# A change to a kernel

A Trainium2 kernel in raw Bass. Each change is traced through the code before it is run; then its result is given, and at the end why.

## The inputs

From the reference program:

~~~python
D_MODEL = 1024
BATCH = 1
SEQ = 128
DEPTH = 1
DEC_BATCH = 1
DEC_SEQ = 512
PAST_LEN = 128
GRID_W = 64
POOL_WIDTH = 512
POOL_GROUPS = 4
POOL_GROUP_DIM = POOL_WIDTH // POOL_GROUPS
POOL_WINDOWS = (2, 4, 8, 16)
N_RET_HEADS = 4
RET_DK = 128
RET_DV = 256
RET_QK_WIDTH = N_RET_HEADS * RET_DK
RET_V_WIDTH = N_RET_HEADS * RET_DV
IN_WIDTH = POOL_WIDTH + 2 * RET_QK_WIDTH + 2 * RET_V_WIDTH
RET_CHUNK = 128
N_BRANCHES = 2
N_EXPERTS = 16
EXPERT_FF = 2816
EC_CAPACITY_FACTOR = 2
ROPE_BASE = 10000.0
EPS = 1e-6
kernel_name = "hybrid_pool_retention_ec_moe_diffusion_step"
_drawn_inputs = setup_inputs
def setup_inputs(seed: int = 0) -> dict:
    key = jax.random.key(seed)
    ks = jax.random.split(key, 26)
    f32 = jnp.float32
    nrm = lambda k, shape, s: jax.random.normal(k, shape, f32) * s
    gamma0 = 1.0 - 2.0 ** (-5.0 - np.arange(N_RET_HEADS, dtype=np.float32))
    decay_init = jnp.asarray(np.log(-np.log(gamma0)).astype(np.float32))
    return {
        "x_prompt": nrm(ks[0], (BATCH, SEQ, D_MODEL), 1.0),
        "x_sample": nrm(ks[1], (DEC_BATCH, DEC_SEQ, D_MODEL), 1.0),
        "c": nrm(ks[2], (DEC_BATCH, D_MODEL), 1.0),
        "state_ret": nrm(ks[3], (DEC_BATCH, DEPTH, 2, N_RET_HEADS, RET_DK, RET_DV), 1.0),
        "c_ctx": nrm(ks[4], (D_MODEL,), 1.0),
        "w_ada": nrm(ks[5], (DEPTH, D_MODEL, 6 * D_MODEL), 0.5 * D_MODEL ** -0.5),
        "b_ada": nrm(ks[6], (DEPTH, 6 * D_MODEL), 0.02),
        "norm1_g": 1.0 + nrm(ks[7], (DEPTH, D_MODEL), 0.02),
        "w_in": nrm(ks[8], (DEPTH, D_MODEL, IN_WIDTH), D_MODEL ** -0.5),
        "w_pool": nrm(ks[9], (DEPTH, POOL_GROUPS, POOL_GROUP_DIM, POOL_GROUP_DIM), POOL_GROUP_DIM ** -0.5),
        "pool_scale": 1.0 + nrm(ks[10], (DEPTH, POOL_WIDTH), 0.02),
        "w_pool_out": nrm(ks[11], (DEPTH, POOL_WIDTH, D_MODEL), POOL_WIDTH ** -0.5),
        "ret_decay": decay_init[None, None, :] + nrm(ks[12], (DEPTH, 2, N_RET_HEADS), 0.05),
        "ret_gn_g": 1.0 + nrm(ks[13], (DEPTH, RET_V_WIDTH), 0.02),
        "w_ret_out": nrm(ks[14], (DEPTH, RET_V_WIDTH, D_MODEL), RET_V_WIDTH ** -0.5),
        "w_branch_gate": nrm(ks[15], (DEPTH, D_MODEL, N_BRANCHES * D_MODEL), D_MODEL ** -0.5),
        "b_branch_gate": nrm(ks[16], (DEPTH, N_BRANCHES * D_MODEL), 0.02),
        "w_out": nrm(ks[17], (DEPTH, D_MODEL, D_MODEL), D_MODEL ** -0.5),
        "norm2_g": 1.0 + nrm(ks[18], (DEPTH, D_MODEL), 0.02),
        "w_router": nrm(ks[19], (DEPTH, D_MODEL, N_EXPERTS), D_MODEL ** -0.5),
        "w_exp_gate": nrm(ks[20], (DEPTH, N_EXPERTS, D_MODEL, EXPERT_FF), D_MODEL ** -0.5),
        "w_exp_up": nrm(ks[21], (DEPTH, N_EXPERTS, D_MODEL, EXPERT_FF), D_MODEL ** -0.5),
        "w_exp_down": nrm(ks[22], (DEPTH, N_EXPERTS, EXPERT_FF, D_MODEL), EXPERT_FF ** -0.5),
        "final_norm_g": 1.0 + nrm(ks[23], (D_MODEL,), 0.02),
    }
def setup_inputs(seed=0):
    import zlib
    import numpy as np
    out = dict(_drawn_inputs(seed))
    spreads = {}
    factors = {'pool_scale': 8.0,
     'ret_gn_g': 8.0,
     'b_branch_gate': 8.0,
     'norm2_g': 8.0,
     'final_norm_g': 2.907}
    for name, (base, spread) in spreads.items():
        noise = np.random.default_rng([zlib.crc32(name.encode()), seed]).standard_normal(out[name].shape)
        drawn = base * np.exp(spread * noise) if base else spread * noise
        out[name] = __import__('jax').numpy.asarray(drawn.astype(out[name].dtype))
    for name, factor in factors.items():
        out[name] = (out[name] * factor).astype(out[name].dtype)
    return out
~~~

## The kernel

This version passes the check below. Parts that the changes do not touch are left out, as marked.

~~~python
import numpy as np
import concourse.bass as bass
from concourse import mybir
from contextlib import ExitStack
F32 = mybir.dt.float32
F32R = mybir.dt.float32r
I32 = mybir.dt.int32
U32 = mybir.dt.uint32
ALU = mybir.AluOpType
ACT = mybir.ActivationFunctionType
AX = mybir.AxisListType
P = 128
D = 1024
KT = D // P
L_S, L_P = 512, 128
NS = L_S // P
NT = NS + 1
T = L_S + L_P
# ... lines 19 to 24 left out
NE = 16
FF = 2816
C_S, C_P = 2 * L_S // NE, 2 * L_P // NE
# ... lines 28 to 41 left out
FH = FF // 2
Q = P // 4
NX = 3
FC = FH // 4
# ... lines 46 to 52 stand in the diff
UP_BANK = (5, 6, 7)
FN = FC // 2
STEP = (("g", 0), ("d", 0), ("g", 1), ("d", 1), ("g", 2), ("d", 2), ("d", 3), ("g", 3), ("u", 0), ("u", 1), ("u", 2), ("u", 3))
POS = {piece: t for t, piece in enumerate(STEP)}
# ... lines 57 to 61 left out
AHEAD = 6
SPARE_END = L_P + Q - C_P
# ... lines 64 to 132 left out
    for kind in ("q", "k"):
# ... lines 134 to 157 left out
    for kind in ("q", "k"):
# ... lines 159 to 164 left out
    for lt in ORDER:
# ... lines 166 to 173 left out
class Plan:
    def __init__(self, units, banks):
        self.at = {u: i for i, (u, _) in enumerate(units)}
# ... lines 177 to 179 left out
    def bank(self, u):
# ... lines 181 to 199 left out
def build(nc, x_prompt, x_sample, c, state_ret, c_ctx, w_ada, b_ada, norm1_g, w_in, w_pool, pool_scale,
# ... lines 201 to 203 left out
    with ctx:
        base = 16512
        def at(name, offset, shape, dt=F32):
            return nc.alloc_sbuf_tensor_at(name, shape, dt, offset=base + offset)
        A, X, CC, RT, HT, M0 = 0, 45056, 65536, 116736, 141312, 174080
# ... lines 209 to 258 left out
        small = misc("small", [P, 64])
        wr_sb = misc("wr_sb", [P, KT, NE])
        wp_sb = misc("wp_sb", [P, 4, P])
        dead = place[0]
# ... lines 263 to 284 left out
        ring = [at(f"ring{i}", o, [P, PIECE]) for i, o in enumerate(
# ... lines 286 to 302 left out
        top_v = at("top_v", dead + 30816, [NE, NX * Q])
        top_i = at("top_i", dead + 31200, [NE, CAP], U32)
        top_f = at("top_f", dead + 31584, [NE, NX * Q])
        x_g, xs_t = at("x_g", dead, [P, NX, DC]), at("xs_t", dead + 3072, [P, NX, KT * Q])
# ... lines 307 to 328 stand in the diff
        gate_p = at("gate_p", dead + 30496, [P, FTH, Q // 2])
        low, high, minus_high = kpow[:, 4:5], kpow[:, 5:6], kpow[:, 6:7]
        def unit(u):
            both = xu_a[:, :, 2 * u:2 * u + 2, :] if u < 8 else xu_b[:, :, 2 * u - 16:2 * u - 14, :]
# ... lines 333 to 335 left out
        bank = [ctx.enter_context(nc.psum_tensor(f"bank{i}", [P, 512], F32)) for i in range(8)]
        ada_ps = bank[7]
        h2_dram = nc.dram_tensor("h2_scratch", (T + Q - C_P, D), F32, kind="Internal").ap()
        acc_dram = nc.dram_tensor("acc_scratch", (T + Q - C_P, D), F32, kind="Internal").ap()
        h2_rows, acc_rows, ys_rows, yp_rows = (
            d.rearrange("t (c w) -> (t c) w", c=4) for d in (h2_dram, acc_dram, y_sample[0], y_prompt[0]))
        ada_dram = nc.dram_tensor("ada_scratch", (96, P), F32, kind="Internal").ap()
        def sem(name):
            return ctx.enter_context(nc.semaphore(name))
# ... lines 345 to 354 left out
        s_x2, s_fg = sem("s_x2done"), sem("s_fg")
        s_ms, s_sqrt, s_rstd, s_xn = sem("s_ms"), sem("s_sqrt"), sem("s_rstd"), sem("s_xn")
# ... lines 357 to 365 left out
        s_mv, s_osq, s_on = sem("s_mv"), sem("s_osq"), sem("s_on")
# ... lines 367 to 373 stand in the diff
        s_mixfree = sem("s_mixfree")
        dve_step, act_step = sem("dve_step"), sem("act_step")
        s_sh2, s_lg = sem("s_sh2"), sem("s_lg")
        wo_full, wo_read = sem("wo_full"), sem("wo_read")
        s_h2, s_h2w, s_acc = sem("s_h2"), [sem(f"s_h2w{i}") for i in range(NT)], sem("s_acc")
        s_rmax, s_rexp, s_aff = sem("s_rmax"), sem("s_rexp"), sem("s_aff")
# ... lines 380 to 387 stand in the diff
        s_topp, s_xp, s_gath0 = sem("s_topp"), sem("s_xp"), sem("s_gath0")
# ... lines 389 to 394 stand in the diff
            r0 = SPARE_END + lt * P if lt < NS else 0
            return slice(r0, r0 + P)
# ... lines 397 to 414 left out
        def landed(n):
# ... lines 416 to 419 left out
        def load_vectors(eng, first, last):
            row = 0
            for i, v in enumerate((c[0], c_ctx, norm1_g[0], norm2_g[0], ret_gn_g[0], pool_scale[0],
                                   b_branch_gate[0], b_ada[0])):
                n = v.shape[0] // P
                if first <= i < last:
                    dst, landed = (cond_rows[row:row + n, :], s_cond) if i < 2 else (vec_rows[row - 16:row - 16 + n, :], s_vec)
# ... lines 427 to 430 left out
        def _(sp):
# ... lines 432 to 465 left out
            def gate_up(s, slot, up, i, e, half, ahead):
                sp.wait_ge(e_used, s + 1)
                src = (w_exp_gate, w_exp_up)[up][0, ahead:NE][expert_at(e)].rearrange("a (p k) f -> p (a k) f", k=KT)\
                    [:, 2 * i:2 * i + 2, (1 - half) * FH:(2 - half) * FH]
                sp.dma_start(ring[slot][:, 0:2 * FH].rearrange("p (k f) -> p k f", f=FH), src).then_inc(e_landed[slot], 16)
            def down(s, slot, i, e, half):
                sp.wait_ge(e_used, s + 1)
                src = w_exp_down[0, expert_at(e), (1 - half) * FH:(2 - half) * FH, :].rearrange("a (p f) d -> p (a f d)", f=FTH)\
                    [:, DOWN_AT[i] * D:(DOWN_AT[i] + DOWN_N[i]) * D]
                sp.dma_start(ring[slot][:, 0:DOWN_N[i] * D], src).then_inc(e_landed[slot], 16)
            def step(s, e, half, e_down):
                for t in range(RING):
                    slot = (FIRST + t) % RING
                    if half and t == EARLY - FIRST:
                        for lt in range(NT):
                            sp.wait_ge(s_h2w[lt], 16)
                    kind, i = STEP[t]
                    if kind == "d":
                        down(s + t, slot, i, e_down, 1 - half)
# ... lines 485 to 502 stand in the diff
        def _(pool):
# ... lines 504 to 517 left out
            ):
                pool.dma_start(dst, src).then_inc(s_const, 16)
# ... lines 520 to 612 left out
            for y in range(24, 40):
                ct, f = divmod(y - 24, 2)
                pool.wait_ge(s_ghi, y + 1)
# ... lines 616 to 623 stand in the diff
                .then_inc(s_warm, 16)
# ... lines 625 to 627 left out
                pool.dma_start(x2[:, lt, :], x_dram(lt)).then_inc(s_x2in[lt], 16)
# ... lines 629 to 645 stand in the diff
            for cnd in range(2):
                for q in range(4):
                    pool.dma_start(g2_q[q * Q:(q + 1) * Q, cnd, :].rearrange("p (j q) -> p j q", j=2),
                                   ada_row(5, cnd)[:, 2 * q:2 * q + 2, :].to_broadcast([Q, 2, P])).then_inc(s_g2, 16)
# ... lines 650 to 661 stand in the diff
            hold()
            def expert(e):
# ... lines 664 to 668 left out
                pool.wait_ge(e_rows, NX * e + NX)
# ... lines 670 to 674 left out
            pool.wait_ge(e_comb, STEPS)
            pool.dma_start(fg_b[:], final_norm_g.rearrange("(a n) -> a n", a=1).to_broadcast([P, D])).then_inc(s_fg, 16)
            for q in range(4):
# ... lines 678 to 692 stand in the diff
            src = tr(("t", kind, lt))
            dst = (q_t if kind == "q" else k_t)[:, :, lt * P:(lt + 1) * P]
            nc.scalar.activation(dst, src[:, :].rearrange("p (a b) -> p a b", a=H), ACT.Copy).then_inc(tr_read["act"], 1)
        def on_t(h, u, tr):
            n = 2 if u < 2 else 1
            src = tr(("on", h, u))[:, 0:n * DV].rearrange("p (t a b) -> p a t b", t=n, a=2)
            dst = o_t[:, 2 * h:2 * h + 2, 2 * u * P:(2 * u + n) * P].rearrange("p a (t b) -> p a t b", t=n)
            nc.scalar.activation(dst, src, ACT.Copy).then_inc(tr_read["act"], 1)
        @block.scalar
        def _(act):
            steps = [0]
            def tick(ins):
                steps[0] += 1
                ins.then_inc(act_step, 1)
                act.wait_ge(act_step, steps[0])
# ... lines 708 to 857 left out
            for b in MAIN:
# ... lines 859 to 866 left out
                for cc in range(4 if kind == "po" else 2):
                    for f in range(2):
# ... lines 869 to 890 left out
                        elif kind in ("sr", "sp"):
# ... lines 892 to 895 left out
                            dst, b0 = (mix, 8) if kind == "sr" else (sig_p, 0)
# ... lines 897 to 974 left out
            def up_copy(r):
                act.wait_ge(e_used, RING * r + RING + FIRST + RING)
                nc.scalar.activation(silu_g[:, 2, :], bank[UP_BANK[2]][:, 0:FC], ACT.Copy).then_inc(s_up2, 1)
# ... lines 978 to 989 left out
            def odd_step(e):
# ... lines 991 to 1000 stand in the diff
                even_step(e)
                odd_step(e)
            evictions(STEPS - 2)
            silu(STEPS - 2)
# ... lines 1005 to 1024 stand in the diff
            def tick(ins):
                steps[0] += 1
                ins.then_inc(dve_step, 1)
                dve.wait_ge(dve_step, steps[0])
# ... lines 1029 to 1131 left out
            def rotate(s):
                kind, lt = "qk"[s // NT], s % NT
                dve.wait_ge(acc_read["act"], ACT_READ[kind, lt])
                if kind == "q":
                    if lt >= 2:
                        dve.wait_ge(tr_full, TR.full(("t", "q", lt - 2)))
                    dst = q_rope[:, lt % 2, :]
                else:
                    dst = k_n[:, lt, :]
# ... lines 1141 to 1198 left out
            def moments(h, u):
                tiles = range(2 * u, min(2 * u + 2, NT))
# ... lines 1201 to 1205 left out
                for lt in tiles:
                    done = s_mv
                    if u < 2:
                        steps[0] += 1
                        done = dve_step
# ... lines 1211 to 1325 left out
            def softmax(group, lo, n):
# ... lines 1327 to 1335 left out
                nc.vector.tensor_tensor(rows, rows, b.unsqueeze(2).to_broadcast([P, n, NE]), ALU.mult).then_inc(s_aff, 1)
            def top_k(group, cap, c0):
                dve.wait_ge(tr_read["act"], TR_ACT["af", group, 0])
# ... lines 1339 to 1352 left out
            residual(2)
            second_norm(2)
            softmax(0, NS, 1)
            residual(3)
            second_norm(3)
            top_k(1, C_P, C_S)
            dve.wait_ge(s_top, C_P // 8)
            tick(nc.vector.tensor_copy(top_f[:, C_S:CAP], top_i[:, C_S:CAP]))
            own = ident[0:NE, NE - 1:NE]
            nc.vector.tensor_scalar(top_v[:, CAP:], top_v[:, C_S:CAP], own, None, ALU.mult)
            nc.vector.scalar_tensor_tensor(out=top_f[:, CAP:], in0=top_f[:, C_S:CAP], scalar=own,
                                           in1=edge[0:NE, 4, :], op0=ALU.mult, op1=ALU.add).then_inc(s_topp, 1)
# ... lines 1365 to 1370 stand in the diff
                nc.vector.tensor_copy(gate_all[:, :, x0:x1].rearrange("p e x -> p x e"), src).then_inc(gate_out, 1)
            def transpose_rows(x, dst=xs_t):
                return nc.vector.transpose(dst[:, x, :].rearrange("p (k t) -> p k t", k=KT),
                                           x_g[:, x, :].rearrange("p (r k) -> p k r", k=KT))
# ... lines 1375 to 1381 stand in the diff
            softmax(1, 0, NS)
            top_k(0, C_S, 0)
            dve.wait_ge(s_top, CAP // 8)
            nc.vector.tensor_copy(top_f[:, 0:C_S], top_i[:, 0:C_S]).then_inc(s_top, 1)
            lists(0, 0, 2, e_idx, s_idx)
# ... lines 1387 to 1393 stand in the diff
                ins.then_inc(s_xn2, 1)
# ... lines 1395 to 1404 left out
            def piece_sums(r, i, first, last):
                slot = (FIRST + POS["g", i]) % RING
                dve.wait_ge(e_landed[slot], 16 * r + (16 if slot >= FIRST else 32))
                w = ring[slot][:, 0:2 * FH].rearrange("p (k c n f) -> p k c n f", k=2, c=4, n=2)
                for j in range(first, last):
                    k, n, kk, nn, sign = SUMS[j]
                    nc.vector.tensor_tensor(sums[:, (N_SUM * i + j) % SUM_SLOTS], w[:, k, :, n, :], w[:, kk, :, nn, :],
                                            ALU.add if sign > 0 else ALU.subtract).then_inc(sums_done, 1)
# ... lines 1413 to 1425 left out
            def combine(r):
# ... lines 1427 to 1453 left out
                nc.vector.tensor_tensor(gate_p[:], turned[:, :, 0:Q // 2], turned[:, :, Q // 2:], ALU.add).then_inc(e_comb, 1)
            def hidden(r, out):
                for x in range(2):
# ... lines 1457 to 1459 left out
                    nc.vector.tensor_tensor(hid[:, x, :], silu_g[:, x, :], bank[UP_BANK[x]][:, 0:FC], ALU.mult).then_inc(e_mul, 1)
                for x in range(2):
                    dve.wait_ge(e_mul, 2 * r + x + 4)
                    nc.vector.transpose(out[:, :, x * Q:(x + 1) * Q],
                                        hid[:, x, :].rearrange("p (r f) -> p f r", f=FTH)).then_inc(e_hid, 1)
# ... lines 1465 to 1469 left out
                nc.vector.tensor_tensor(out[:, :, 2 * Q:].rearrange("p f (j t) -> p f j t", j=2),
                                        turned.rearrange("p f (j t) -> p f j t", j=2),
# ... lines 1472 to 1478 stand in the diff
            tick(nc.vector.tensor_tensor(first, part[0], part[1], ALU.add))
            tick(nc.vector.tensor_tensor(first, first, part[2], ALU.add))
            tick(nc.vector.tensor_tensor(first, first, part[3], ALU.add))
# ... lines 1482 to 1486 left out
            dve.wait_ge(s_acc, 16 * NT)
# ... lines 1488 to 1490 left out
            def products(i):
                for x in range(NX):
                    dve.wait_ge(e_silu if x < 2 else e_comb, x % 2 + 1)
                    nc.vector.tensor_tensor(hid[:, x, :], silu_g[:, x, :], bank[UP_BANK[x]][:, 0:FC], ALU.mult).then_inc(e_mul, 1)
            def hidden_transpose(i, out):
                for x in range(NX):
                    dve.wait_ge(e_mul, NX * i + x + 1)
                    nc.vector.transpose(out[:, :, x * Q:(x + 1) * Q],
                                        hid[:, x, :].rearrange("p (r f) -> p f r", f=FTH)).then_inc(e_hid, 1)
            def scaled(dst, x):
                return nc.vector.scalar_tensor_tensor(
# ... lines 1502 to 1508 stand in the diff
                    scaled(out_rows[:, x, :], x).then_inc(e_out, 1)
            def rows_second(e):
                nc.vector.tensor_copy(idx_scatter[:].unsqueeze(1), idx_all[:, expert_at(e), :]).then_inc(e_idx, 1)
                for x in range(NX):
                    scaled(hid[:, x, 0:DC], x).then_inc(e_out, 1)
                for x in range(NX):
                    dve.wait_ge(e_out, 2 * NX * e + NX + x + 1)
                    nc.vector.tensor_tensor(out_rows[:, x, :], out_rows[:, x, :], hid[:, x, 0:DC], ALU.add).then_inc(e_rows, 1)
            def down_done(r):
                dve.wait_ge(e_used, RING * r + RING + FIRST + POS["d", 3] + 1)
            def even_step(e):
                nc.vector.tensor_copy(idx_gather[:].unsqueeze(1), idx_all[:, expert_at(e + 1), :]).then_inc(e_idx, 1)
# ... lines 1521 to 1529 left out
            def odd_step(e):
# ... lines 1531 to 1533 left out
                dve.wait_ge(e_rows, NX * e + NX)
                combine(2 * e + 1)
# ... lines 1536 to 1545 stand in the diff
            products(0)
            hidden_transpose(0, hid_t)
            with dve.Fori(0, NE - 1) as e:
                even_step(e)
                odd_step(e)
            done = 2 * NX * (NE - 1)
            step_sums(STEPS - 2)
            down_done(STEPS - 2)
# ... lines 1554 to 1581 stand in the diff
            def acc(u):
# ... lines 1583 to 1594 left out
            def ada(b):
                n = INDEX["ada", b]
                pe.wait_ge(*landed(n))
# ... lines 1598 to 1867 left out
            def router(i):
                lt = ORDER[i]
                pe.wait_ge(tr_read["act"], TR_READ_H2[lt])
                for k in range(KT):
                    ins = mm(bank[LG_BANK[lt]][:, lt * NE:(lt + 1) * NE], h2_t[:, i % 2, k * P:(k + 1) * P], wr_sb[:, k, :],
                             start=k == 0, stop=k == KT - 1)
                    if i == 3 and k == 0:
                        ins.then_inc(e_used, EARLY - 3)
                ins.then_inc(s_lg, 1)
            def aff_transpose(group, tiles):
                pe.wait_ge(s_aff, 2 - group)
                o = tr(("af", group, 0))
                for lt in tiles:
                    ins = transpose(o[0:NE, (lt % NS) * P:(lt % NS + 1) * P], aff[:, lt, :])
                    if lt == 0:
                        ins.then_inc(e_used, RING - EARLY)
                ins.then_inc(tr_full, 1)
            def spread(unit, top, tiles):
                o = tr(unit)
                for x in tiles:
                    for c in range(4):
# ... lines 1889 to 1901 stand in the diff
                pe.wait_ge(w_lo_done, NTH["wo", j])
                for i in range(2):
                    if j == 0:
                        wo_banks(i)
                    for kk in range(2):
                        if i == 0:
                            pe.wait_ge(s_glo, 24 + 2 * (2 * j + kk + 1))
                        for z in range(3):
                            for c in range(2):
# ... lines 1911 to 1913 left out
                                elif j == 3 and kk == 1 and z + i + c == 0:
                                    ins.then_inc(e_used, 1)
# ... lines 1916 to 1938 left out
            h2_transpose(4)
# ... lines 1940 to 1947 stand in the diff
                prompt_rows(t)
            def keep_warm(n):
                for i in range(n):
                    mm(bank[3][0:Q, 0:P], ident[:, 0:Q], ident[:, 0:P], start=True, stop=True)
# ... lines 1952 to 1958 stand in the diff
                w = ring[slot][:, 0:DOWN_N[i] * D].rearrange("p (f d) -> p f d", d=D)
                for j in range(DOWN_N[i]):
                    f = DOWN_AT[i] + j
                    for x in range(NX):
                        for c in range(4):
                            ins = mm(bank[5 + x // 2][c * Q:(c + 1) * Q, x % 2 * DC:(x % 2 + 1) * DC],
                                     hid_t[:, f, x * Q:(x + 1) * Q], w[:, j, c * DC:(c + 1) * DC],
                                     start=f == 0 and x != 1, stop=f == FTH - 1, skip_group_check=True)
                ins.then_inc(e_used, 1)
            def gate(r, i, slot):
# ... lines 1969 to 1980 left out
                ins.then_inc(e_used, 1)
            def up(i, slot):
                w = ring[slot][:, 0:2 * FH].rearrange("p (k f) -> p k f", f=FH)
                for x in range(NX) if i else reversed(range(NX)):
                    for kk in range(2):
                        k = 2 * i + kk
                        for c in range(4):
                            ins = mm(bank[UP_BANK[x]][c * Q:(c + 1) * Q, 0:FC], xs_t[:, x, k * Q:(k + 1) * Q],
                                     w[:, kk, c * FC:(c + 1) * FC], start=k == 0, stop=k == KT - 1)
                    if i == 3 and x < 2:
# ... lines 1991 to 1998 stand in the diff
                    kind, i = STEP[t]
# ... lines 2000 to 2006 left out
                    if (kind, i) == ("u", 0):
                        pe.wait_ge(e_xt, r + 2)
                        pe.wait_ge(e_out, NX * r + NX)
                    pe.wait_ge(e_landed[slot], 16 * r + (16 if slot >= FIRST else 32))
                    if kind == "g":
                        gate(r, i, slot)
                    elif kind == "d":
# ... lines 2014 to 2021 stand in the diff
                w = ring[slot][:, 0:DOWN_N[i] * D].rearrange("p (f d) -> p f d", d=D)
                for j in range(DOWN_N[i]):
                    f = DOWN_AT[i] + j
                    for c in range(4):
# ... lines 2026 to 2046 stand in the diff
           + [(k, 0, T, 2 * k + 2) for k in range(2, KT)])
# ... lines 2048 to 2088 left out
~~~

## The check

Each version is built for the chip and then run in the instruction-level simulator with its race detector on. The run must end, and the outputs must be finite and agree with the reference within bounds. A version can fail by a data race, a semaphore race, a deadlock, NaN or inf, wrong values, a read of memory that it has not written, or a refusal by the build. The simulator fills memory that was never written with NaN and refuses most reads of bytes that still belong to an earlier tile.

## Change 1, to the kernel above

~~~diff
--- before.py
+++ after.py
@@ -46,7 +46,11 @@
 DC = D // 4
 RING = 12
 STEPS = 2 * NE
-FIRST = 8
+FIRST = 6
+EARLY_PIECES = (("g", 0), ("g", 1), ("u", 0), ("u", 1), ("u", 2), ("u", 3), ("g", 2), ("g", 3))
+Y_ORDER = (4, 0, 1, 2, 3)
+ROW_ORDER = (2, 0, 1)
+NI = 6
 PIECE = 3 * D
 DOWN_AT, DOWN_N = (0, 3, 6, 9), (3, 3, 3, 2)
 EARLY = 9
@@ -307,22 +311,23 @@
         silu_g, hid = at("silu_g", dead + 6144, [P, NX, FC]), at("hid", dead + 10368, [P, NX, FC])
         hid_t, hid_last = at("hid_t", dead + 14592, [P, FTH, NX * Q]), at("hid_last", dead + 18816, [P, FTH, NX * Q])
         g2_q, out_rows = at("g2_q", dead + 23040, [P, 2, DC]), at("out_rows", dead + 25088, [P, NX, DC])
-        idx_all = at("idx_all", dead + 31968, [P, NE, NX], I32)
+        idx_all = at("idx_all", dead + 32544, [P, NE, NI], I32)
         gate_all = at("gate_all", dead + 32160, [P, NE, NX])
         gate_cur = at("gate_cur", dead + 32352, [P, NX])
-        idx_gather = at("idx_gather", dead + 32384, [P, NX], I32)
-        idx_scatter = at("idx_scatter", dead + 32416, [P, NX], I32)
+        idx_gather = at("idx_gather", dead + 32384, [P, NI], I32)
+        idx_scatter = at("idx_scatter", dead + 32416, [P, NI], I32)
         warm_idx, warm_rows = at("warm_idx", dead + 32448, [16, 1], I32), at("warm_rows", dead + 25856, [16, P])
         fg_b = at("fg_b", A + 36864, [P, D])
-        assert dead + 32544 <= 229344 - base, dead
+        assert dead + 32928 <= 229344 - base, dead
         y_tile = at("y_tile", A + 40960, [P, NT, D])
         y_sq = at("y_sq", dead + 6144, [P, D])
         fg_q = at("fg_q", dead + 28160, [P, DC])
         same_row = at("same_row", dead + 31232, [P, P])
         idx_last = at("idx_last", dead + 32480, [P, 2], I32)
         sums = at("sums", A + 36864, [P, SUM_SLOTS, 4, FN])
+        extra = [at(f"extra{i}", A + 36864 + 12288 * i, [P, PIECE]) for i in range(2)]
         own_low = at("own_low", A + 59392, [P, 2, FN])
-        xu_a, xu_b = at("xu_a", 12288 + 8192, [P, KT // 2, 16, Q // 2]), at("xu_b", 98304 + 11264, [P, KT // 2, 4, Q // 2])
+        xu_a, xu_b = at("xu_a", 98304 + 8192, [P, KT // 2, 16, Q // 2]), at("xu_b", 122880 + 11264, [P, KT // 2, 4, Q // 2])
         xs_n = at("xs_n", 171008, [P, NX, KT * Q])
         v_pair, own_sum, v_back = (at(n, dead + 18816 + 1408 * i, [P, 2, FN]) for i, n in enumerate(("v_pair", "own_sum", "v_back")))
         v_both = at("v_both", dead + 29184, [P, FN])
@@ -367,7 +372,7 @@
         s_adar, s_adaw, s_bc = sem("s_adar"), sem("s_adaw"), sem("s_bc")
         s_gsil, s_gmul, s_ghi, s_glo = sem("s_gsil"), sem("s_gmul"), sem("s_ghi"), sem("s_glo")
         acc_read["state"], acc_read["product"] = s_state, s_gmul
-        s_outr = sem("s_outr")
+        s_outr, s_outp = sem("s_outr"), sem("s_outp")
         s_last, s_row, s_rsq, s_rsum, s_rroot, s_rfin = (sem(n) for n in ("s_last", "s_row", "s_rsq", "s_rsum", "s_rroot", "s_rfin"))
         s_pool, s_pooled = sem("s_pool"), sem("s_pooled")
         s_x2in = [sem(f"s_x2in{i}") for i in range(NT)]
@@ -380,8 +385,8 @@
         s_top, s_idx = sem("s_top"), sem("s_idx")
         e_landed = [sem(f"e_landed{i}") for i in range(RING)]
         e_used = sem("e_used")
+        x_landed, e_extra = [sem("x_landed0"), sem("x_landed1")], sem("e_extra")
         e_silu, e_mul, e_hid, e_xt, e_rows = (sem(n) for n in ("e_silu", "e_mul", "e_hid", "e_xt", "e_rows"))
-        s_spare = sem("s_spare")
         sums_done, e_comb, e_evict, e_pair, e_up = (sem(n) for n in ("sums_done", "e_comb", "e_evict", "e_pair", "e_up"))
         s_up2, s_upt, x_dve, x_act, s_xn2 = (sem(n) for n in ("s_up2", "s_upt", "x_dve", "x_act", "s_xn2"))
         s_hold = sem("s_hold")
@@ -389,6 +394,8 @@
         e_out, e_idx, e_gath, s_g2 = sem("e_out"), sem("e_idx"), sem("e_gath"), sem("s_g2")
         s_warm, s_zero, s_eps, s_fin, s_y, s_out = sem("s_warm"), sem("s_zero"), sem("s_eps"), [sem(f"s_fin{i}") for i in range(NT)], sem("s_y"), sem("s_out")
         block = ctx.enter_context(nc.Block())
+        def early_piece(t):
+            return (ring[t], e_landed[t]) if t < FIRST else (extra[t - FIRST], x_landed[t - FIRST])
         def x_dram(lt):
             return x_sample[0, lt * P:(lt + 1) * P, :] if lt < NS else x_prompt[0]
         def scratch_rows(lt):
@@ -485,18 +492,19 @@
                     else:
                         gate_up(s + t, slot, int(kind == "u"), i, e, half, 1 - half)
             for t in range(FIRST):
-                gate_up(t, t, t // 4, t % 4, 0, 0, 0)
+                gate_up(t, t, int(EARLY_PIECES[t][0] == "u"), EARLY_PIECES[t][1], 0, 0, 0)
             with sp.Fori(0, NE - 1) as e:
                 step(2 * RING * e + FIRST, e, 1, e)
                 step(2 * RING * e + FIRST + RING, e, 0, e)
             step(2 * RING * (NE - 1) + FIRST, NE - 1, 1, NE - 1)
             for i in range(4):
-                down(STEPS * RING - 4 + i, FIRST + i, i, NE - 1, 1)
-            for lt in range(NT):
-                sp.wait_ge(s_y, lt + 1)
+                down((STEPS - 1) * RING + FIRST + i, FIRST + i, i, NE - 1, 1)
+            for j, lt in enumerate(Y_ORDER):
+                sp.wait_ge(s_y, j + 1)
                 dst = y_sample[0, lt * P:(lt + 1) * P, :] if lt < NS else y_prompt[0]
-                sp.dma_start(dst, y_tile[:, lt, :]).then_inc(s_out, 16)
-            sp.wait_ge(s_out, 16 * NT)
+                sp.dma_start(dst, y_tile[:, lt, :]).then_inc(s_out if lt < NS else s_outp, 16)
+            sp.wait_ge(s_out, 16 * NS)
+            sp.wait_ge(s_outp, 16)
             sp.wait_ge(s_outr, 16 * NX)
             sp.wait_ge(s_stdma, 16 * 2 * H)
         @block.gpsimd
@@ -616,8 +624,6 @@
                 n, ps = PO_SPAN[f][1] - PO_SPAN[f][0], slice(*PO_POS[f])
                 nc.gpsimd.tensor_tensor(merged[:, ps, 1, ct, :], po_tmp[:, y % 2, 0:n].rearrange("p (t q) -> p t q", q=P),
                                         merged[:, ps, 0, ct, :].bitcast(F32), ALU.subtract).then_inc(s_glo, 1)
-            for d in (h2_dram, acc_dram):
-                pool.dma_start(d[L_P:SPARE_END, :], x_prompt[0, 0:Q - C_P, :]).then_inc(s_spare, 16)
             nc.gpsimd.memset(warm_idx[:], 0).then_inc(s_zero, 1)
             pool.wait_ge(s_zero, 1)
             pool.indirect_dma_start(warm_rows[:], None, ada_dram, bass.IndirectOffsetOnAxis(warm_idx[:, 0:1], 0))\
@@ -629,17 +635,27 @@
             def gather_rows(idx, x, landed):
                 pool.indirect_dma_start(x_g[:, x, :], None, h2_rows, bass.IndirectOffsetOnAxis(idx[:, x:x + 1], 0))\
                     .then_inc(landed, 16)
+            def prompt_slots(c):
+                return slice(c * Q, c * Q + C_P)
+            def gather_prompt(idx, source):
+                for c in range(4):
+                    pool.indirect_dma_start(x_g[prompt_slots(c), 2, :], None, source,
+                                            bass.IndirectOffsetOnAxis(idx[0:C_P, 2 + c:3 + c], 0)).then_inc(e_gath, 16)
             for i, lt in enumerate(ORDER):
                 if i == NT - 1:
-                    pool.wait_ge(s_spare, 32)
                     pool.wait_ge(s_h2w[NS], 16)
                     pool.wait_ge(tr_read["dve"], TR_DVE["ix", 1, 0])
-                    pool.indirect_dma_start(x_g[:, 2, :], None, h2_rows[0:4 * SPARE_END],
-                                            bass.IndirectOffsetOnAxis(idx_all[:, 0, 2:3], 0)).then_inc(e_gath, 16)
+                    gather_prompt(idx_all[:, 0, :], h2_rows[0:4 * SPARE_END])
                 pool.wait_ge(s_h2, 2 * i + 2)
                 pool.dma_start(acc_dram[scratch_rows(lt), :], x2[:, lt, :]).then_inc(s_acc, 16)
                 pool.dma_start(h2_dram[scratch_rows(lt), :], h2[:, i % 2, :]).then_inc(s_h2w[lt], 16)
             pool.wait_ge(s_acc, 16 * NT)
+            for t in range(FIRST, 8):
+                dst, landed = early_piece(t)
+                i = EARLY_PIECES[t][1]
+                pool.dma_start(dst[:, 0:2 * FH].rearrange("p (k f) -> p k f", f=FH),
+                               w_exp_gate[0, 0].rearrange("(p k) f -> p k f", k=KT)[:, 2 * i:2 * i + 2, FH:2 * FH])\
+                    .then_inc(landed, 16)
             for lt in range(NT):
                 pool.wait_ge(s_h2w[lt], 16)
             pool.wait_ge(tr_full, TR.full(("h2", ORDER[-1], 1)))
@@ -650,12 +666,16 @@
             def hold():
                 nc.gpsimd.tensor_tensor(small[:, 62:64], kpow[:, 0:2], kpow[:, 0:2], ALU.add).then_inc(s_hold, 1)
             def gather(idx):
-                for x in range(NX):
+                for x in range(2):
                     gather_rows(idx, x, e_gath)
+                gather_prompt(idx, h2_rows)
             def scatter():
-                for x in range(NX):
+                for x in range(2):
                     pool.indirect_dma_start(acc_rows, bass.IndirectOffsetOnAxis(idx_scatter[:, x:x + 1], 0), out_rows[:, x, :],
                                             None, compute_op=ALU.add).then_inc(s_acc, 16)
+                for c in range(4):
+                    pool.indirect_dma_start(acc_rows, bass.IndirectOffsetOnAxis(idx_scatter[0:C_P, 2 + c:3 + c], 0),
+                                            out_rows[prompt_slots(c), 2, :], None, compute_op=ALU.add).then_inc(s_acc, 16)
             pool.wait_ge(e_idx, 1)
             gather_rows(idx_all[:, 0, :], 0, s_gath0)
             gather_rows(idx_all[:, 0, :], 1, e_gath)
@@ -678,15 +698,19 @@
                 pool.dma_start(fg_q[q * Q:(q + 1) * Q, :],
                                final_norm_g.rearrange("(a n) -> a n", a=4)[q:q + 1, :].to_broadcast([Q, DC])).then_inc(s_fg, 16)
             pool.wait_ge(e_xt, 2 * NE)
-            pool.wait_ge(s_acc, 16 * NT + 16 * NX * (NE - 1))
-            for lt in range(NT):
-                pool.dma_start(y_tile[:, lt, :], acc_dram[scratch_rows(lt), :]).then_inc(s_fin[lt], 16)
+            pool.wait_ge(s_acc, 16 * NT + 16 * NI * (NE - 1))
             for x in range(NX):
                 pool.indirect_dma_start(x_g[:, x, :], None, acc_rows, bass.IndirectOffsetOnAxis(idx_all[:, NE - 1, x:x + 1], 0))\
                     .then_inc(e_gath, 16)
-            pool.wait_ge(s_out, 16 * NT)
-            for x in range(NX):
-                pool.wait_ge(s_rfin, x + 1)
+            pool.wait_ge(e_landed[FIRST + 3], 16 * STEPS)
+            for lt in Y_ORDER:
+                pool.dma_start(y_tile[:, lt, :], acc_dram[scratch_rows(lt), :]).then_inc(s_fin[lt], 16)
+            for j, x in enumerate(ROW_ORDER):
+                if j == 0:
+                    pool.wait_ge(s_outp, 16)
+                else:
+                    pool.wait_ge(s_out, 16 * NS)
+                pool.wait_ge(s_rfin, j + 1)
                 rows, idx = (ys_rows, idx_last[:, x:x + 1]) if x < 2 else (yp_rows, idx_all[:, NE - 1, x:x + 1])
                 pool.indirect_dma_start(rows, bass.IndirectOffsetOnAxis(idx, 0), out_rows[:, x, :], None).then_inc(s_outr, 16)
         def qk_t(kind, lt, tr):
@@ -991,10 +1015,10 @@
                 evictions(2 * e + 1)
                 silu(2 * e + 1)
                 up_copy(2 * e + 1)
-            act.wait_ge(e_used, RING + 3)
+            act.wait_ge(e_used, RING + 1)
             act.wait_ge(e_xt, 2)
             unit_copies(None, xs_t)
-            act.wait_ge(e_used, RING + 4)
+            act.wait_ge(e_extra, 2)
             for x in range(NX):
                 nc.scalar.activation(silu_g[:, x, :], bank[x][:, 0:FC], ACT.Silu).then_inc(e_silu if x < 2 else e_comb, 1)
             with act.Fori(0, NE - 1) as e:
@@ -1005,20 +1029,34 @@
             up_copy(STEPS - 2)
             nc.scalar.activation(small[:, 60:61], small[:, 46:47], ACT.Sqrt).then_inc(s_sqrt, 1)
             act.wait_ge(e_hid, NX * STEPS)
-            for lt in range(NT):
+            def y_root(j):
+                lt = Y_ORDER[j]
                 act.wait_ge(s_fin[lt], 16)
                 nc.scalar.activation(y_sq[:], y_tile[:, lt, :], ACT.Square, accum_out=small[:, lt:lt + 1])\
                   .then_inc(act_step, 1)
-                act.wait_ge(act_step, NT + lt + 1)
+                act.wait_ge(act_step, NT + j + 1)
                 nc.scalar.activation(small[:, 16 + lt:17 + lt], small[:, lt:lt + 1], ACT.Sqrt, bias=small[:, 46:47],
                                      scale=1.0 / D).then_inc(s_sqrt, 1)
-            for x in range(NX):
-                act.wait_ge(s_row, x + 1)
-                nc.scalar.activation(y_sq[:, x * DC:(x + 1) * DC], out_rows[:, x, :], ACT.Square,
+            def row_square(j):
+                x = ROW_ORDER[j]
+                act.wait_ge(s_row, j + 1)
+                nc.scalar.activation(hid[:, x, 0:DC], out_rows[:, x, :], ACT.Square,
                                      accum_out=small[:, 5 + x:6 + x]).then_inc(s_rsq, 1)
-                act.wait_ge(s_rsum, x + 1)
+            def row_root(j):
+                x = ROW_ORDER[j]
+                act.wait_ge(s_rsum, j + 1)
                 nc.scalar.activation(small[:, 8 + x:9 + x], bank[UP_BANK[x]][:, 0:1], ACT.Sqrt, bias=small[:, 46:47],
                                      scale=1.0 / D).then_inc(s_rroot, 1)
+            row_square(0)
+            row_square(1)
+            row_root(0)
+            y_root(0)
+            row_square(2)
+            row_root(1)
+            y_root(1)
+            row_root(2)
+            for j in range(2, NT):
+                y_root(j)
         @block.vector
         def _(dve):
             steps = [0]
@@ -1365,6 +1403,8 @@
             def lists(group, x0, x1, index_out, gate_out):
                 src = tr(("ix", group, 0))[:, x0 * NE:x1 * NE].rearrange("p (x e) -> p x e", e=NE)
                 base = kpow[:, 2 + (group == 0):3 + (group == 0)]
+                for c in range(1, 4) if group else ():
+                    nc.vector.tensor_scalar(idx_all[:, :, 2 + c], src[:, 0, :], 4.0, float(c), ALU.mult, ALU.add)
                 nc.vector.tensor_scalar(idx_all[:, :, x0:x1].rearrange("p e x -> p x e"), src, 4.0, base,
                                         ALU.mult, ALU.add).then_inc(index_out, 1)
                 src = tr(("ga", group, 0))[:, x0 * NE:x1 * NE].rearrange("p (x e) -> p x e", e=NE)
@@ -1375,7 +1415,7 @@
             residual(4)
             lists(1, 2, 3, tr_read["dve"], tr_read["dve"])
             second_norm(4)
-            dve.wait_ge(e_gath, 16)
+            dve.wait_ge(e_gath, 64)
             tick(transpose_rows(2))
             own_x = xs_t[:, 2, :].rearrange("p (k t) -> p k t", k=KT)
             nc.vector.tensor_copy(own_x[:, :, Q // 2:], own_x[:, :, 0:Q // 2]).then_inc(s_xp, 1)
@@ -1387,7 +1427,7 @@
             src = tr(("ix", 0, 0))[:, 0:2 * NE].rearrange("p (x e) -> p x e", e=NE)[:, :, NE - 1]
             nc.vector.tensor_scalar(idx_last[:], src, 4.0, kpow[:, 2:3], ALU.mult, ALU.add)
             def x_transpose(e):
-                dve.wait_ge(e_gath, 16 * NX * e + 32)
+                dve.wait_ge(e_gath, 16 * NI * e + 80 - 16 * NI)
                 dve.wait_ge(e_xt, 2 * e)
                 for x in range(NX):
                     ins = transpose_rows(x, xs_n)
@@ -1472,7 +1512,7 @@
                                         gate_p[:].unsqueeze(2).to_broadcast([P, FTH, 2, Q // 2]), ALU.mult).then_inc(e_hid, 1)
             dve.wait_ge(s_gath0, 16)
             transpose_rows(0)
-            dve.wait_ge(e_gath, 32)
+            dve.wait_ge(e_gath, 80)
             transpose_rows(1).then_inc(e_xt, 2)
             part = [ident[:, c * Q:(c + 1) * Q] for c in range(4)]
             first = same_row[:, 0:Q]
@@ -1502,7 +1542,7 @@
                     out=dst, in0=bank[5 + x // 2][:, x % 2 * DC:(x % 2 + 1) * DC], scalar=gate_cur[:, x:x + 1],
                     in1=g2_q[:, x // 2, :], op0=ALU.mult, op1=ALU.mult)
             def rows_first(e):
-                dve.wait_ge(s_acc, 16 * NT + 16 * NX * e)
+                dve.wait_ge(s_acc, 16 * NT + 16 * NI * e)
                 nc.vector.tensor_copy(gate_cur[:].unsqueeze(1), gate_all[:, expert_at(e), :]).then_inc(s_idx, 1)
                 dve.wait_ge(s_idx, e + 2)
                 for x in range(NX):
@@ -1536,10 +1576,11 @@
                 next_sums(2 * e + 2)
                 piece_sums(2 * e + 2, 1, 0, 2)
                 hidden(2 * e + 1, hid_t)
-            dve.wait_ge(e_used, RING + 3)
+            dve.wait_ge(e_used, RING + 1)
             nc.vector.memset(unit(V5)[:, :, Q // 2:], 0.0)
             nc.vector.memset(unit(V6)[:, :, 0:Q // 2], 0.0)
             unit_sums(xs_t, 1)
+            dve.wait_ge(e_extra, 2)
             next_sums(0)
             piece_sums(0, 1, 0, 2)
             dve.wait_ge(e_used, RING + FIRST)
@@ -1554,28 +1595,39 @@
             rows_first(NE - 1)
             combine(STEPS - 2)
             hidden(STEPS - 2, hid_last)
-            dve.wait_ge(s_fg, 16 * 5)
-            for lt in range(NT):
-                dve.wait_ge(s_sqrt, 2 * NT + 1 + lt + 1)
+            def y_scale(j):
+                lt = Y_ORDER[j]
+                dve.wait_ge(s_sqrt, 2 * NT + 1 + j + 1)
                 tick(nc.vector.reciprocal(small[:, 24 + lt:25 + lt], small[:, 16 + lt:17 + lt]))
                 nc.vector.scalar_tensor_tensor(out=y_tile[:, lt, :], in0=y_tile[:, lt, :], scalar=small[:, 24 + lt:25 + lt],
                                                in1=fg_b[:], op0=ALU.mult, op1=ALU.mult).then_inc(s_y, 1)
-            dve.wait_ge(e_gath, 16 * NX * NE + 32)
+            def row_sum(j):
+                x = ROW_ORDER[j]
+                dve.wait_ge(s_last, j + 1)
+                nc.vector.scalar_tensor_tensor(out=hid[:, x, 0:DC], in0=bank[x][:, 0:DC], scalar=gate_cur[:, x:x + 1],
+                                               in1=g2_q[:, x // 2, :], op0=ALU.mult, op1=ALU.mult).then_inc(e_out, 1)
+                dve.wait_ge(e_rows, NX * (NE - 1) + x + 1)
+                dve.wait_ge(e_out, done + NX + j + 1)
+                nc.vector.tensor_tensor(out_rows[:, x, :], out_rows[:, x, :], hid[:, x, 0:DC], ALU.add).then_inc(s_row, 1)
+            def row_scale(j):
+                x = ROW_ORDER[j]
+                dve.wait_ge(s_rroot, j + 1)
+                tick(nc.vector.reciprocal(small[:, 11 + x:12 + x], small[:, 8 + x:9 + x]))
+                nc.vector.scalar_tensor_tensor(out=out_rows[:, x, :], in0=out_rows[:, x, :], scalar=small[:, 11 + x:12 + x],
+                                               in1=fg_q[:], op0=ALU.mult, op1=ALU.mult).then_inc(s_rfin, 1)
+            dve.wait_ge(s_fg, 16 * 5)
+            dve.wait_ge(e_gath, 16 * NI * (NE - 1) + 80 + 16 * NX)
             for x in range(NX):
                 dve.wait_ge(e_out, done + x + 1)
                 nc.vector.tensor_tensor(out_rows[:, x, :], out_rows[:, x, :], x_g[:, x, :], ALU.add).then_inc(e_rows, 1)
             dve.wait_ge(e_hid, NX * STEPS)
-            for x in range(NX):
-                dve.wait_ge(s_last, x + 1)
-                nc.vector.scalar_tensor_tensor(out=hid[:, x, 0:DC], in0=bank[x][:, 0:DC], scalar=gate_cur[:, x:x + 1],
-                                               in1=g2_q[:, x // 2, :], op0=ALU.mult, op1=ALU.mult).then_inc(e_out, 1)
-                dve.wait_ge(e_rows, NX * (NE - 1) + x + 1)
-                dve.wait_ge(e_out, done + NX + x + 1)
-                nc.vector.tensor_tensor(out_rows[:, x, :], out_rows[:, x, :], hid[:, x, 0:DC], ALU.add).then_inc(s_row, 1)
-                dve.wait_ge(s_rroot, x + 1)
-                tick(nc.vector.reciprocal(small[:, 11 + x:12 + x], small[:, 8 + x:9 + x]))
-                nc.vector.scalar_tensor_tensor(out=out_rows[:, x, :], in0=out_rows[:, x, :], scalar=small[:, 11 + x:12 + x],
-                                               in1=fg_q[:], op0=ALU.mult, op1=ALU.mult).then_inc(s_rfin, 1)
+            for j in range(NX):
+                row_sum(j)
+            row_scale(0)
+            for j in range(NT):
+                y_scale(j)
+            row_scale(1)
+            row_scale(2)
         @block.tensor
         def _(pe):
             mm = nc.tensor.matmul
@@ -1889,13 +1941,14 @@
                         ins = mm(o[c * Q:(c + 1) * Q, x * NE:(x + 1) * NE], top[:, x * Q:(x + 1) * Q], ident[0:NE, 0:NE],
                                  start=True, stop=True)
                 ins.then_inc(tr_full, 1)
-            def gate_up(up, i, slot, tiles):
-                w = ring[slot][:, 0:2 * FH].rearrange("p (k f) -> p k f", f=FH)
+            def gate_up(t, tiles):
+                kind, i = EARLY_PIECES[t]
+                w = early_piece(t)[0][:, 0:2 * FH].rearrange("p (k f) -> p k f", f=FH)
                 for kk in range(2):
                     k = 2 * i + kk
                     for x in tiles:
                         for c in range(4):
-                            ins = mm(bank[UP_BANK[x] if up else x][c * Q:(c + 1) * Q, 0:FC], xs_t[:, x, k * Q:(k + 1) * Q],
+                            ins = mm(bank[UP_BANK[x] if kind == "u" else x][c * Q:(c + 1) * Q, 0:FC], xs_t[:, x, k * Q:(k + 1) * Q],
                                      w[:, kk, c * FC:(c + 1) * FC], start=k == 0, stop=k == KT - 1)
                 return ins
             for j in range(4):
@@ -1940,8 +1993,8 @@
             router(4)
             aff_transpose(0, range(NS))
             def prompt_rows(t):
-                pe.wait_ge(e_landed[t], 16)
-                gate_up(t // 4, t % 4, t, (2,))
+                pe.wait_ge(early_piece(t)[1], 16)
+                gate_up(t, (2,))
             pe.wait_ge(wo_read, 2 * NT)
             pe.wait_ge(s_xp, 1)
             for t in range(AHEAD):
@@ -1952,7 +2005,7 @@
             pe.wait_ge(s_top, CAP // 8 + 1)
             spread(("ix", 0, 0), top_f, (0, 1))
             spread(("ga", 0, 0), top_v, (0, 1))
-            for t in range(AHEAD, FIRST):
+            for t in range(AHEAD, 8):
                 keep_warm(1 + t - AHEAD)
                 prompt_rows(t)
             def down(i, slot):
@@ -1991,8 +2044,8 @@
                         ins.then_inc(e_up, 1)
                 ins.then_inc(e_used, 1)
             pe.wait_ge(e_xt, 1)
-            for t in range(FIRST):
-                gate_up(t // 4, t % 4, t, (0, 1)).then_inc(e_used, 1)
+            for t in (0, 1, 6, 7, 2, 3, 4, 5):
+                gate_up(t, (0, 1)).then_inc(e_used if t < FIRST else e_extra, 1)
             with pe.Fori(0, STEPS - 1) as r:
                 for t in range(RING):
                     slot = (FIRST + t) % RING
@@ -2014,8 +2067,9 @@
                         down(i, slot)
                     else:
                         up(i, slot)
-            def row_sums(x):
-                pe.wait_ge(s_rsq, x + 1)
+            def row_sums(j):
+                x = ROW_ORDER[j]
+                pe.wait_ge(s_rsq, j + 1)
                 mm(bank[UP_BANK[x]][:, 0:1], same_row[:], small[:, 5 + x:6 + x], start=True, stop=True).then_inc(s_rsum, 1)
             def down_last(x, i):
                 slot = FIRST + i
@@ -2026,21 +2080,17 @@
                         ins = mm(bank[x][c * Q:(c + 1) * Q, 0:DC], hid_last[:, f, x * Q:(x + 1) * Q],
                                  w[:, j, c * DC:(c + 1) * DC], start=f == 0, stop=f == FTH - 1)
                 return ins
-            for i in range(2):
+            for i in range(3):
                 pe.wait_ge(e_landed[FIRST + i], 16 * STEPS)
                 for x in range(NX):
                     if i == 0:
                         pe.wait_ge(e_hid, NX * (STEPS - 1) + x + 1)
                     down_last(x, i)
-            for x in range(NX):
-                for i in range(2, 4):
-                    if x == 0:
-                        pe.wait_ge(e_landed[FIRST + i], 16 * STEPS)
-                    ins = down_last(x, i)
-                    if x and i == 2:
-                        row_sums(x - 1)
-                ins.then_inc(s_last, 1)
-            row_sums(NX - 1)
+            pe.wait_ge(e_landed[FIRST + 3], 16 * STEPS)
+            for x in ROW_ORDER:
+                down_last(x, 3).then_inc(s_last, 1)
+            for j in range(NX):
+                row_sums(j)
 N_CONST = 6
 A1_SH, A1_SC = 256, 288
 H_UNITS = ([(0, 0, L_S, 1), (1, 0, L_S, 2), (0, L_S, T, 3), (1, L_S, T, 4)]
~~~

### Trace

1. The hunks in order.
 - Constants: `FIRST` 8→6, new `EARLY_PIECES`, `Y_ORDER`, `ROW_ORDER`, `NI = 6`.
 - SBUF: `idx_all` moves and widens, `idx_gather`/`idx_scatter` widen, `extra` is added, `xu_a`/`xu_b` move.
 - Semaphores: `s_outp`, `x_landed`, `e_extra` added; `s_spare` removed.
 - SP: early loads, last downs, output order.
 - Pool: spare fill removed, prompt rows gathered and scattered in four 16-row DMAs, early pieces 6 and 7 loaded into `extra`, tail reordered.
 - ACT: `e_used`/`e_extra` waits, tail reordered.
 - DVE: `lists` writes columns 3 to 5; `e_gath` and `s_acc` thresholds, including `x_transpose`; tail reordered.
 - PE: `gate_up(t, tiles)`, early order, tail.

2. Index space. `idx_all` is 16*6*4 = 384 bytes, dead+32544 to dead+32928, above `idx_last` (32480 to 32488). `idx_gather` is 24 bytes, 32384 to 32408, below `idx_scatter` at 32416, which ends at 32440, below `warm_idx` at 32448. Nothing overlaps. `place[0]` is left out, so the total cannot be formed; growth is 384 bytes.

3. Does column 2+c hold the right row index? C_P = 2*128/16 = 16. Column 2 on partition p is 4*token plus `kpow[:, 2]`; columns 3, 4, 5 are 4*token plus 1, 2, 3 on every partition, and partitions 0 to 15 hold the 16 prompt tokens. `x_g[c*32 : c*32+16, 2]` then receives quarter c. The three added `tensor_scalar` writes precede the write that carries `index_out` on the strict FIFO of VectorE. The gather waits for that increment.

4. Rows 16 to 31 of each quadrant of `x_g[:, 2, :]` are no longer gathered. Do they reach a product at the start? `transpose_rows(2)` puts them in columns 16 to 31 of each k group, and `own_x[:, :, Q // 2:]` is overwritten from columns 0 to 15 after a `tick`. For expert 0 they are replaced. The bytes' earlier owner in the dead region and the later unit copies are in left-out lines.

5. Ring arithmetic. Slot = (6+t)%12: g0→6, d0→7, g1→8, d1→9, g2→10, d2→11, d3→0, g3→1, u0..u3→2..5. The early order 0,1,6,7,2,3,4,5 increments `e_used` only for t<6, so releases stay in slot order: 12 becomes 18 = RING+FIRST. The load for slot 0 has s=12 and waits 13, after early piece 0. The last downs have s = 31*12+6+i = 378+i and wait 379+i; `e_used` reaches 12+6+31*12 = 390. Slot 6 lands 31+1 = 32 times, matching `16 * STEPS`. No cycle appears.

6. `extra` covers A+36864 to A+61440, the bytes of `sums` and `own_low`. Can DVE overwrite them early? `next_sums(0)` now follows `dve.wait_ge(e_extra, 2)`, which needs both PE reads. The write side waits `s_acc` 16*NT. The earlier tenants' placements are left out, so whether `h2` is among them cannot be told. `xu_a` at 98304+8192 needs a slot that holds only d3 (8192 bytes) after its early piece; the wait `RING + 1` agrees with slot 0, though the ring offsets are left out.

7. `e_gath` totals. Initially `gather_prompt` gives 4*16 = 64 and row set 1 gives 16, total 80; row set 0 goes to `s_gath0`. `dve.wait_ge(e_gath, 64)` and `dve.wait_ge(e_gath, 80)` fit. Each `gather` in the expert loop is 2+4 = 6 DMAs, 96. After the gather issued in iteration e the total is 80+96(e+1). After 15 iterations it is 1520, and the final three make 1568; DVE waits 16*6*15+80+48 = 1568. So the loop holds exactly 15 gathers, one for expert e+1 in iteration e.

8. Does `x_transpose` wait for its gather? The old line was `16 * NX * e + 32`, with total 32+48(e+1) after iteration e. In iteration 0 the old kernel needed 80, so its argument must be e+1: argument e gives 32, which the initial gathers already meet, and argument e+2 asks at iteration 14 for 32+48*16 = 800 while only 752 exist, a deadlock. The companion wait `e_xt, 2 * e` fits e+1 as well: `e_xt` starts at 2.

9. New line: `dve.wait_ge(e_gath, 16 * NI * e + 80 - 16 * NI)`. With argument 1 it is 96+80-96 = 80, where 176 is needed. With argument 2 it is 176 where 272 is needed; with argument 15 it is 1424 where 1520 is needed. Every trip is one whole gather short, and the first threshold is one that DVE has already passed before the loop.

10. Does another wait order the gather before `transpose_rows(x, xs_n)`? `rows_first` waits `s_acc` at 16*NT+96e, which covers scatters of previous experts, not this gather. `e_idx` and, in iteration 0, `e_xt` come from DVE's own side. On Pool the scatter is issued after a gather, but the Trainium skill's DMA page states that two DMAs are not ordered and that only the full completion semaphore says data has landed. In iteration 0 the DVE read of `x_g` and the six DMA writes for expert 1 therefore have nothing between them.

11. `s_acc`: each scatter adds 96; `16 * NI * e` and the Pool wait `16 * NI * (NE - 1)` agree. Only this sibling threshold lost a term.

12. Tail. DVE runs `row_sum` 0..2, `row_scale(0)`, the `y_scale` calls, then the other scales. ACT alternates `row_square`, `row_root`, `y_root`; `row_root(2)` needs PE's third `row_sums`, which needs only `s_rsq` 3, already given. SP counts 4 sample outputs on `s_out` and one prompt output on `s_outp`; Pool waits on those before the row scatters. `row_square` now writes `hid`, after the add that read it has raised `s_row`. This closes without a cycle.

13. Weighing: the short wait of steps 8 to 10 leaves the DVE read of `x_g` unordered with the gather DMAs in the first loop iteration, on every schedule. It comes before stale rows could give wrong outputs. The unseen call argument is fixed by the old count. The forecast is a data race on `x_g`.

Verdict before the run: it fails with a data race (chance of passing: 5 in 100).

### Result

The version read memory that it had not written, or went out of bounds.

~~~text
RuntimeError: Attempt to read data for sbuf tensor x_g_160 (id: 117) accessed memory that's potentially conflicting with
  - sh2_prompt_153 (line 211, 
~~~

## Trying a fix

The message, cut after `line 211,`, says that a read of `x_g_160` meets bytes still owned by `sh2_prompt_153`; 160, 153 and id 117 are tensor labels. `gather_prompt` writes partitions c*32 to c*32+15 of `x_g[:, 2, :]`, but `transpose_rows(2)` reads all 128. The upper 16 partitions of each quadrant were never written as `x_g`. The narrowed gather set this off; step 4 followed only the transposed values. A repair must write those partitions once, after the old tenant's last use and before the DMAs. Pool, behind the waits that guarded the full-width gather, is that place, and no later gather disturbs the filler. Separately, steps 8 to 10 found the `x_transpose` threshold one gather (96) short; by the old count its argument is likely e+1, so `- 16 * NI` must go too.

~~~diff
--- before.py
+++ after.py
@@ -646,4 +646,6 @@
                     pool.wait_ge(s_h2w[NS], 16)
                     pool.wait_ge(tr_read["dve"], TR_DVE["ix", 1, 0])
+                    nc.gpsimd.memset(x_g[:, 2, :], 0.0).then_inc(s_zero, 1)
+                    pool.wait_ge(s_zero, 2)
                     gather_prompt(idx_all[:, 0, :], h2_rows[0:4 * SPARE_END])
                 pool.wait_ge(s_h2, 2 * i + 2)
@@ -1428,5 +1430,5 @@
             nc.vector.tensor_scalar(idx_last[:], src, 4.0, kpow[:, 2:3], ALU.mult, ALU.add)
             def x_transpose(e):
-                dve.wait_ge(e_gath, 16 * NI * e + 80 - 16 * NI)
+                dve.wait_ge(e_gath, 16 * NI * e + 80)
                 dve.wait_ge(e_xt, 2 * e)
                 for x in range(NX):
~~~

The memset gives every partition of `x_g[:, 2, :]` a finite owner before the four DMAs, and `s_zero` at 2 orders them. The loop threshold becomes 176 to 1520, the totals after each gather. Risks: a left-out use of `s_zero`, a call argument other than e+1, the unseen placement of what `extra` and `xu_a` share bytes with, or a consumer that needs real values in the upper 16 partitions. The counts are exact, so passing is somewhat more likely than not. Chance of passing: 64 in 100.

The patched version passed the check.

The run confirms that the memset and the restored threshold pass together; neither was tried alone, and the patched version was not run on a chip. The argument e+1 was a guess at left-out lines.

The memset makes the reported read legal; for the first transpose it changes no value that is used, since the copy replaces the columns from the gaps. The restored count mends the threshold, if the left-out argument is e+1. The change survives; the four prompt gathers now wait for one memset. Clearing only the gap partitions, by a DMA, would not need that wait, but the transpose would have to wait for the clearing.

Three statements need correction:
- "no later gather disturbs the filler": the three tail gathers write all of `x_g[:, x, :]`, column 2 included.
- "before the DMAs": the gaps only have to be written before the transpose.
- "followed only the transposed values": step 4 also left the earlier owner open.

## Why change 1 failed

The deciding rule stands under "The check": most reads of bytes that still belong to an earlier tile are refused. Before the change, the one gather of column 2 wrote all 128 partitions, so it also made every byte the transpose's own input.

The threshold has its own rule, from the Trainium skill's DMA page: only the full completion count says that data has landed. The old `16 * NX * e + 32` counted every gather up to the one being read.

On a chip the reported read would be harmless (not run): for this first transpose, the printed copy overwrites exactly the columns that come from the gap partitions. The short `x_transpose` threshold is a separate fault that could harm a chip.

The trace in hindsight. Step 4 saw that rows 16 to 31 of each quadrant are no longer gathered, then asked only whether they "reach a product" and answered "For expert 0 they are replaced." It left the earlier owner of the bytes open, although that owner decides whether the read is legal. Comparing `slice(c * Q, c * Q + C_P)` with the full-partition `x_g[:, x, :]` in `transpose_rows` shows 64 partitions written against 128 read.

Steps 8 to 10 inferred a second fault from the counts, and the patched version restores the full count for the inferred argument e+1. No run reported that race. Step 13 ranked it first, although the initial prompt transpose executes before the expert loop.

The trace lists the removal of the spare fill in step 1 and never checks it. The tail still gathers `acc_rows` through all 128 partitions of `idx_all[:, NE - 1, x:x + 1]`, column 2 included. The patched version passed without the fill, so the check found no read of unwritten rows there. The printed factor `own` suggests why: it is 1 only for expert NE - 1, whose gap slots then likely repeat real prompt rows, while `edge` is left out.

To carry over. When a full-tile gather becomes several partial ones, compare the partitions written with those read by the first consumer; a later overwrite of that consumer's output does not make its unwritten input legal.
